# A change to a kernel

A Trainium2 kernel in Tile for eight cores. Each change is traced through the code before it is run; then its result is given, and at the end why.

## The inputs

From the reference program:

~~~python
D_MODEL = 1024
BATCH = 1
SEQ = 512
DEPTH = 1
FOX_HEADS = 8
FOX_HEAD_DIM = 64
FOX_WIDTH = FOX_HEADS * FOX_HEAD_DIM
Q_BLOCK = 128
SSD_HEADS = 8
SSD_HEAD_DIM = 64
SSD_WIDTH = SSD_HEADS * SSD_HEAD_DIM
SSD_GROUPS = 2
SSD_STATE = 64
SSD_CONV = 4
SSD_CHUNK = 128
SSD_CONV_DIM = SSD_WIDTH + 2 * SSD_GROUPS * SSD_STATE
S5_GROUP = 16
S5_WIDTH = 512
S5_GROUPS = S5_WIDTH // S5_GROUP
S5_STATE = 64
D_FF = 2816
FFN_CONV = 3
N_BRANCH = 3
BRANCH_WIDTH = 512
ALPHA = (2 * DEPTH) ** 0.25
BETA = (8 * DEPTH) ** -0.25
LN_EPS = 1e-5
RMS_EPS = 1e-5
D_IN_PROJ = 3 * FOX_WIDTH + FOX_HEADS + SSD_WIDTH + SSD_CONV_DIM + SSD_HEADS + S5_WIDTH + N_BRANCH * D_MODEL
kernel_name = "fox_ssd_s5_gated_hybrid_deepnorm"
_first_inputs = setup_float32
_narrow_inputs = setup_float32
~~~

The reference program's inputs, by name, type and shape, before any split over the cores:

~~~text
x: bfloat16 [1, 512, 1024]
w_in: bfloat16 [1, 1024, 6416]
fox_f_bias: bfloat16 [1, 8]
ssd_conv_w: bfloat16 [1, 4, 768]
ssd_conv_b: bfloat16 [1, 768]
ssd_dt_bias: bfloat16 [1, 8]
ssd_a_log: bfloat16 [1, 8]
ssd_d: bfloat16 [1, 8]
ssd_norm_w: bfloat16 [1, 512]
s5_a_re: bfloat16 [1, 32, 64]
s5_a_im: bfloat16 [1, 32, 64]
s5_b_re: bfloat16 [1, 32, 64, 16]
s5_b_im: bfloat16 [1, 32, 64, 16]
s5_c_re: bfloat16 [1, 32, 16, 64]
s5_c_im: bfloat16 [1, 32, 16, 64]
s5_log_step: bfloat16 [1, 32]
s5_d: bfloat16 [1, 512]
s5_w_glu: bfloat16 [1, 512, 512]
s5_b_glu: bfloat16 [1, 512]
w_branch: bfloat16 [1, 3, 512, 1024]
b_gate: bfloat16 [1, 3, 1024]
w_out: bfloat16 [1, 1024, 1024]
ln1_g: bfloat16 [1, 1024]
ln1_b: bfloat16 [1, 1024]
ffn_w_up: bfloat16 [1, 1024, 5632]
ffn_conv_w: bfloat16 [1, 3, 5632]
ffn_conv_b: bfloat16 [1, 5632]
ffn_w_down: bfloat16 [1, 2816, 1024]
ln2_g: bfloat16 [1, 1024]
ln2_b: bfloat16 [1, 1024]
~~~

## The kernel

This version passes the check below. Parts that the changes do not touch are left out, as marked.

~~~python
import math
import ml_dtypes
import numpy as np
import concourse.bass as bass
from concourse import mybir
F32 = mybir.dt.float32
BF = mybir.dt.bfloat16
A = mybir.AluOpType
AF = mybir.ActivationFunctionType
AX = mybir.AxisListType
ALL8 = ("core_a", "core_b", "hbm")
GROUPS = [list(range(8))]
O_Q, O_K, O_V, O_F, O_Z, O_X, O_DT, O_U, O_G = 0, 512, 1024, 1536, 1544, 2056, 2824, 2832, 3344
DFF = 2816
ALPHA = 2.0 ** 0.25
MAGIC = 12582912.0
def input_shard_spec():
    return {
        "fox_f_bias": (None, ALL8),
        "ssd_dt_bias": (None, ALL8),
        "ssd_a_log": (None, ALL8),
        "ssd_d": (None, ALL8),
# ... lines 23 to 34 left out
def _const_table():
# ... lines 36 to 40 left out
    dvec = np.tile(np.arange(9), (128, 1))
    cvec = np.tile(np.arange(64), (128, 1))
    sgn = np.where(p < 64, 1.0, -1.0)[:, None]
    gmask = np.stack([(p // 16 == g) for g in range(4)], 1)
# ... lines 45 to 50 left out
def kernel(tc, ins, outs):
    nc = tc.nc
    V, S, G, T, Y = nc.vector, nc.scalar, nc.gpsimd, nc.tensor, nc.sync
    out = outs[0][0]
    x, w_in = ins["x"][0], ins["w_in"][0]
    pid = nc.partition_id()
# ... lines 57 to 61 left out
    ET = mybir.EngineType
    with st:
# ... lines 64 to 72 left out
        TAGS = {"xs": "big_a", "ro": "big_a", "ncm": "big_b", "rx": "big_b"}
        def tl(shape, dt, name):
            if name in W32:
                return sb.tile(shape, dt, name=name, tag="w32", bufs=14)
            if name in W16:
                return sb.tile(shape, dt, name=name, tag="w16", bufs=8)
            if name in TAGS:
                return sb.tile(shape, dt, name=name, tag=TAGS[name])
            return sb.tile(shape, dt, name=name)
        def ps(dt=F32, n=512):
            return pp.tile([128, n], dt, name="ps", tag="ps", bufs=6)
        def acc():
            return pp.tile([128, 512], F32, name="acc", tag="acc", bufs=2)
# ... lines 86 to 92 left out
        w3 = w_in.rearrange("(k p) c -> p k c", p=128)
        w_fd = tl([128, 8, 2], BF, "w_fd")
        wall = sb.tile([128, 7, 8, 128], BF, name="wall", tag="big16a")
        w_uc, w_xb, w_qk, w_vz = [wall[:, i] for i in range(4)]
        w_g = [wall[:, 4 + r] for r in range(3)]
        grp = pid // 4
        colb = tl([128, 21], BF, "colb")
        brow = tl([1, 3, 64], BF, "brow")
        m8 = tl([128, 8], F32, "m8")
        cw = ins["ssd_conv_w"][0].rearrange("k c -> c k")
        cb = ins["ssd_conv_b"]
        one = lambda n: ins[n][0].rearrange("(c o) -> c o", o=1)
        def wcol(q, dst, off, n=64):
            q.dma_start(out=dst, in_=w3[:, :, bass.ds(off, n)])
        V.memset(colb[:], 0.0)
        with nc.allow_non_contiguous_dma(reason="small parameters"):
            S.dma_start(out=ct[:], in_=ctab[:, :])
            G.dma_start(out=ls[:], in_=ins["s5_log_step"][0].partition_broadcast(128))
            Y.dma_start(out=xs[:, 0, :], in_=xr[:, 0, :])
            Y.dma_start(out=xs[:, 1, :], in_=xr[:, 1, :])
            for i, nm in enumerate(("s5_a_re", "s5_a_im")):
                S.dma_start(out=sar[:, i], in_=ins[nm][0].unsqueeze(1).to_broadcast([4, 2, 64]))
            for i, off in enumerate((O_F, O_DT)):
                S.dma_start(out=w_fd[:, :, i:i + 1], in_=w3[:, :, bass.ds(off + pid, 1)])
            G.dma_start(out=colb[0:64, 0:1], in_=ins["fox_f_bias"][0].partition_broadcast(64))
            G.dma_start(out=colb[64:128, 0:1], in_=ins["ssd_dt_bias"][0].partition_broadcast(64))
            Y.dma_start(out=xs[:, 2, :], in_=xr[:, 2, :])
            Y.dma_start(out=xs[:, 3, :], in_=xr[:, 3, :])
            G.dma_start(out=colb[:, 1:2], in_=ins["ssd_a_log"][0].partition_broadcast(128))
            G.dma_start(out=colb[64:128, 13:17], in_=cw[bass.ds(640 + grp * 64, 64), :])
            G.dma_start(out=colb[0:64, 9:13], in_=cw[bass.ds(pid * 64, 64), :])
            G.dma_start(out=colb[64:128, 9:13], in_=cw[bass.ds(512 + grp * 64, 64), :])
            wcol(Y, w_uc[:, :, 0:64], O_U + pid * 64)
            wcol(Y, w_uc[:, :, 64:128], O_X + 640 + grp * 64)
            wcol(Y, w_xb[:, :, 0:64], O_X + pid * 64)
            wcol(Y, w_xb[:, :, 64:128], O_X + 512 + grp * 64)
            for i, nm in enumerate(("s5_b_re", "s5_b_im")):
                G.dma_start(out=b1[64 * i:64 * i + 64], in_=ins[nm][0].rearrange("g n h -> n g h"))
            G.dma_start(out=brow[:, 0, :], in_=cb[:, bass.ds(pid * 64, 64)])
            G.dma_start(out=brow[:, 1:3, :], in_=cb[:, 512:768].rearrange("o (t s) -> o t s", t=2)[:, :, bass.ds(grp * 64, 64)])
            wcol(Y, w_qk[:, :, 0:64], O_Q + pid * 64)
            wcol(Y, w_qk[:, :, 64:128], O_K + pid * 64)
            for i, nm in enumerate(("s5_c_re", "s5_c_im")):
                Y.dma_start(out=cn1[:, i, :], in_=ins[nm][0].rearrange("g h n -> (g h) n"))
            wcol(Y, w_vz[:, :, 0:64], O_V + pid * 64)
            wcol(Y, w_vz[:, :, 64:128], O_Z + pid * 64)
            G.dma_start(out=colb[0:64, 5:6], in_=one("s5_d"))
            G.dma_start(out=colb[0:64, 2:3], in_=ins["ssd_d"][0].partition_broadcast(64))
            for r in range(3):
                wcol(Y, w_g[r], O_G + r * 1024 + pid * 128, 128)
            Y.dma_start(out=colb[:, 6:9], in_=ins["b_gate"][0].rearrange("r d -> d r"))
            Y.dma_start(out=colb[64:128, 3:4], in_=one("ssd_norm_w"))
            Y.dma_start(out=colb[:, 17:21], in_=ins["s5_b_glu"][0].rearrange("(q a) -> q a", a=4))
            Y.dma_start(out=m8[:], in_=mtab[bass.ds(pid, 1), :].partition_broadcast(128))
        wg = tl([128, 4, 512], BF, "wg")
        Y.dma_start(out=wg[:], in_=ins["s5_w_glu"][0].rearrange("(q a) c -> q a c", a=4))
        wab = tl([128, 3, 4, 128], BF, "wab")
        Y.dma_start(out=wab[:], in_=ins["w_branch"][0].rearrange("b (q a) c -> q b a c", a=4))
        wo = tl([128, 8, 1024], BF, "wo")
        Y.dma_start(out=wo[:], in_=ins["w_out"][0].rearrange("(k p) c -> p k c", p=128))
        xres = tl([128, 512], BF, "xres")
        for h in range(2):
            Y.dma_start(out=xres[64 * h:64 * h + 64], in_=x[bass.ds(pid * 64, 64), 512 * h:512 * h + 512])
        lnp = tl([128, 4, 512], BF, "lnp")
        for i, nm in enumerate(("ln1_g", "ln1_b", "ln2_g", "ln2_b")):
            for h in range(2):
                Y.dma_start(out=lnp[64 * h:64 * h + 64, i, :],
                            in_=ins[nm][0, 512 * h:512 * h + 512].partition_broadcast(64))
        MS = (128, 128, 96)
        fcr = tl([4, 2, 352], BF, "fcr")
        for h in range(2):
            Y.dma_start(out=fcr[0:3, h, :], in_=ins["ffn_conv_w"][0][:, bass.ds(DFF * h + pid * 352, 352)])
            Y.dma_start(out=fcr[3:4, h, :], in_=ins["ffn_conv_b"][:, bass.ds(DFF * h + pid * 352, 352)])
        wu = tl([128, 8, 704], BF, "wu")
        wu3 = ins["ffn_w_up"][0].rearrange("(k p) c -> p k c", p=128)
        wdv = ins["ffn_w_down"][0].rearrange("(r c) d -> c r d", r=8)
        wdt = [None] * 3
        def load_down(m, wt=None):
            wdt[m] = sb.tile([128, 8, 1024], BF, name=f"wd{m}", tag=("wd0", "big16a", "big16b")[m])
            if wt is None:
                Y.dma_start(out=wdt[m][0:MS[m]], in_=wdv[128 * m:128 * m + MS[m]])
                return
            with tc.issue_after(wt.ins):
                G.dma_start(out=wdt[m][0:MS[m]], in_=wdv[128 * m:128 * m + MS[m]])
        for h in range(2):
            Y.dma_start(out=wu[:, :, 352 * h:352 * h + 352], in_=wu3[:, :, bass.ds(DFF * h + pid * 352, 352)])
        load_down(0)
        def cst(i):
            return ct[:, offs[i][0]:offs[i][1]]
        idb, mask_t, mask_q, pairb, dvec, cvec, sgnb, nsgnb, gmaskb = [cst(i) for i in range(9)]
        oneb = tl([128, 512], BF, "oneb")
        V.memset(oneb[:], 1.0)
        def keep_warm(n):
            wps = ps()
            for _ in range(n):
                T.matmul(wps[:], lhsT=oneb[:, 0:128], rhs=oneb[:], start=True, stop=True)
        keep_warm(5)
        nhalf = tl([128, 4], F32, "nhalf")
# ... lines 191 to 195 left out
        onesr = tl([128, 512], F32, "onesr")
# ... lines 197 to 201 left out
        dec = tl([128, 4, 64], F32, "dec")
# ... lines 203 to 205 left out
        V.tensor_copy(sg6[:], ct[:, offs[6][0]:offs[8][1]])
        sgn, nsgn, gmask = sg6[:, 0:1], sg6[:, 1:2], sg6[:, 2:6]
        xtg = sb.tile([128, 16, 512], BF, name="xtg", tag="big16b")
        xT = xtg[:, 0:8, :]
        tg = xtg[0:64, 8:16, :].rearrange("p (g y) l -> p g (y l)", g=4)
        def xt_pe(b):
            tp = ps(BF, 1024)
            for k in range(8):
                T.transpose(tp[:, k * 128:k * 128 + 128], xs[:, b, k * 128:k * 128 + 128], idb)
            return tp[:].rearrange("p (k r) -> p k r", k=8)
        def xt_copy(b, tv):
            V.tensor_copy(xT[:, 0:4, b * 128:b * 128 + 128], tv[:, 0:4, :])
            S.copy(xT[:, 4:8, b * 128:b * 128 + 128], tv[:, 4:8, :])
        def frac(dst, src, tmp):
            V.tensor_scalar(tmp, src, MAGIC, MAGIC, op0=A.add, op1=A.subtract)
            V.tensor_tensor(dst, src, tmp, op=A.subtract)
        step = tl([128, 4], F32, "step")
        S.activation(step[:], ls[:], AF.Exp)
        tv0 = xt_pe(0)
        sps = ps(BF, 1024)
        for i in range(2):
            T.transpose(sps[:, 4 * i:4 * i + 4], sar[:, i].rearrange("g t n -> g (t n)"), idb[0:4, 0:4])
# ... lines 228 to 232 left out
        tv3 = xt_pe(3)
# ... lines 234 to 245 left out
        mag = tl([128, 4, 9], F32, "mag")
# ... lines 247 to 252 left out
        xt_copy(2, tv2)
        S.activation(mag[:], tmp_m[:], AF.Exp)
        frac(t8[:], t8[:], tq[:])
        ang = tl([128, 2, 292], F32, "ang")
        angt = tl([128, 2, 292], F32, "angt")
        a_s = ang[:, 1, 0:36].rearrange("p (g d) -> p g d", g=4)
        a_c = ang[:, 1, 36:292].rearrange("p (g c) -> p g c", g=4)
        w_fdr = tl([128, 8, 128], BF, "w_fdr")
        def rep(i):
            V.tensor_copy(w_fdr[:, :, 64 * i:64 * i + 64], w_fd[:, :, i:i + 1].to_broadcast([128, 8, 64]))
        rep(0)
        xt_copy(3, tv3)
        rep(1)
        na = tl([128, 1], F32, "na")
        S.activation(na[:], colb[:, 1:2], AF.Exp)
        def proj(w):
            o = ps()
            for k in range(8):
                T.matmul(o[:], lhsT=w[:, k, :], rhs=xT[:, k, :], start=(k == 0), stop=(k == 7))
            return o
        fd = proj(w_fdr)
        V.tensor_tensor(a_s, turn[:].unsqueeze(2).to_broadcast([128, 4, 9]), dv_b, op=A.mult)
        V.tensor_tensor(a_c, t8[:].unsqueeze(2).to_broadcast([128, 4, 64]),
                        cvec.unsqueeze(1).to_broadcast([128, 4, 64]), op=A.mult)
# ... lines 277 to 284 left out
        V.tensor_tensor(den, t0, t1, op=A.add)
        V.reciprocal(den, den)
        V.tensor_scalar(na[:], na[:], -1.0, None, op0=A.mult)
        V.tensor_copy(dec[:], mag[:, :, 8:9].to_broadcast([128, 4, 64]))
        V.memset(dec[:, :, 0:1], 0.0)
        sp = tl([128, 512], F32, "sp")
        S.activation(sp[:], fd[:], AF.Softplus, scale=nsgn, bias=sb0[:])
        uc = proj(w_uc)
        dgx = tl([128, 4, 128], BF, "dgx")
        dgc = tl([128, 4, 64], BF, "dgc")
        V.tensor_tensor(dgc[64:128], idb[64:128, 64:128].unsqueeze(1).to_broadcast([64, 4, 64]),
                        colb[64:128, 13:17].unsqueeze(2).to_broadcast([64, 4, 64]), op=A.mult)
        V.tensor_tensor(dgx[:], idb.unsqueeze(1).to_broadcast([128, 4, 128]),
                        colb[:, 9:13].unsqueeze(2).to_broadcast([128, 4, 128]), op=A.mult)
        junk = tl([1, 2], F32, "junk")
        S.activation(junk[:], nhalf[0:1, 0:2], AF.Silu)
        cs = tl([128, 2, 292], F32, "cs")
        S.activation(cs[:], ang[:], AF.Sin, scale=6.283185)
        COS, SIN = cs[:, 0, 36:292], cs[:, 1, 36:292]
        cum = tl([128, 512], F32, "cum")
        V.tensor_tensor_scan(cum[:], onesr[:], sp[:], 0.0, op0=A.mult, op1=A.add)
        cfb = tl([128, 512], F32, "cfb")
        ab = tl([128, 512], F32, "ab")
        for h in range(2):
            sl = slice(64 * h, 64 * h + 64)
# ... lines 310 to 314 left out
        for i in range(4):
            G.tensor_tensor(ncm[:, i, 128 * i:128 * i + 128], cfb[:, 128 * i:128 * i + 128], mask_q, op=A.add)
            if i > 0:
                G.tensor_copy(ncm[:, i, 0:128 * i], cfb[:, 0:128 * i])
        ucb = tl([128, 512], BF, "ucb")
        S.copy(ucb[:], uc[:])
        u = ucb[0:64]
        xb = proj(w_xb)
        xbb = tl([128, 512], BF, "xbb")
        S.copy(xbb[:], xb[:])
        def conv(lhs, src, m, b0):
            o = ps()
            T.matmul(o[0:m, :], lhsT=lhs[:, 3, :], rhs=src, start=True, stop=False, skip_group_check=True)
            for k in (1, 2, 3):
                T.matmul(o[0:m, k:512], lhsT=lhs[:, 3 - k, :], rhs=src[:, 0:512 - k], start=False, stop=False,
                         skip_group_check=True)
            T.matmul(o[0:m, :], lhsT=brow[0:1, b0:b0 + m // 64, :].rearrange("o t c -> o (t c)"), rhs=oneb[0:1, :],
                     start=False, stop=True, skip_group_check=True)
            return o
        cps = ps(BF, 1024)
        T.transpose(cps[:, 0:64], cn1[:].rearrange("p t n -> p (t n)"), idb[0:64, 0:64])
        T.transpose(cps[0:64, 64:128], cn1[:, 1, :], idb[0:64, 0:64])
        T.transpose(cps[64:128, 64:128], cn1[:, 0, :], idb[0:64, 0:64])
        cc = conv(dgc[64:128], ucb[64:128], 64, 2)
        qk = proj(w_qk)
        c2 = tl([64, 512], BF, "c2")
        bm2 = tl([64, 512], BF, "bm2")
        xs2 = tl([64, 512], BF, "xs2")
        S.activation(c2[:], cc[0:64, :], AF.Silu)
        b2s = tl([128, 4, 16], F32, "b2s")
        V.tensor_scalar(b2s[0:64], b1[64:128], -1.0, None, op0=A.mult)
        V.tensor_copy(b2s[64:128], b1[0:64])
        PQ = tl([128, 2, 4, 9], F32, "PQ")
        V.tensor_tensor(PQ[:], cs[:, :, 0:36].rearrange("p t (g d) -> p t g d", g=4),
                        mag[:].unsqueeze(1).to_broadcast([128, 2, 4, 9]), op=A.mult)
        p1, q1 = PQ[:, 0, :, 1], PQ[:, 1, :, 1]
        V.tensor_scalar(nre, p1, -1.0, None, op0=A.add)
        V.tensor_tensor(t1, q1, aim[:], op=A.mult)
# ... lines 353 to 355 left out
        V.tensor_tensor(t0, t0, t1, op=A.add)
        V.tensor_tensor(t2, t2, t3, op=A.subtract)
        V.tensor_tensor(kre, t0, den, op=A.mult)
        V.tensor_tensor(kim, t2, den, op=A.mult)
        kre_b = kre.unsqueeze(2).to_broadcast([128, 4, 16])
        kim_b = kim.unsqueeze(2).to_broadcast([128, 4, 16])
        bb = tl([128, 2, 4, 16], F32, "bb")
# ... lines 363 to 368 left out
        V.tensor_tensor(bb[:, 1], bb[:, 1], tb[:, 1], op=A.subtract)
        bad = tl([128, 8, 4, 16], BF, "bad")
        bt1 = tl([128, 8, 4, 16], F32, "bt1")
        bt2 = tl([128, 8, 4, 16], F32, "bt2")
        def dgh(ap):
            return ap.rearrange("p g d -> p d g")[:, 0:8, :].unsqueeze(3).to_broadcast([128, 8, 4, 16])
        def bgh(ap):
            return ap.unsqueeze(1).to_broadcast([128, 8, 4, 16])
        V.tensor_tensor(bt1[:], dgh(PQ[:, 0]), bgh(bb[:, 0]), op=A.mult)
        V.tensor_tensor(bt2[:], dgh(PQ[:, 1]), bgh(bb[:, 1]), op=A.mult)
        V.tensor_copy(bbp[:].rearrange("p (g x) -> p g x", x=80)[:, :, 0:16], bb[:, 0])
        V.tensor_tensor(bad[:], bt1[:], bt2[:], op=A.add)
        c12 = tl([128, 2, 64], F32, "c12")
        V.tensor_scalar(c12[:, 0], cps[:, 0:64], sgn, None, op0=A.mult)
# ... lines 383 to 385 left out
        for (dst, i) in ((ct1, 0), (ct2, 1)):
            G.tensor_tensor(dst[:], PQ[:, i].unsqueeze(3).to_broadcast([128, 4, 9, 16]),
                            c12[:, i].rearrange("p (g h) -> p g h", g=4).unsqueeze(2).to_broadcast([128, 4, 9, 16]),
                            op=A.mult)
        am = tl([128, 4, 128], F32, "am")
        G.tensor_tensor(am[:], ab[:].rearrange("p (b l) -> p b l", b=4),
                        mask_t.unsqueeze(1).to_broadcast([128, 4, 128]), op=A.add)
        cx = conv(dgx, xbb[:], 128, 0)
        qT = tl([64, 512], BF, "qT")
        kT = tl([64, 512], BF, "kT")
        S.activation(qT[:], qk[0:64, :], AF.Copy, scale=-0.125)
        S.copy(kT[:], qk[64:128, :])
        tps = ps(BF, 1024)
        for d in range(8):
            T.transpose(tps[0:64, d * 128:d * 128 + 128], bad[:, d].rearrange("p g h -> p (g h)"), idb)
        tsb = tl([64, 1024], BF, "tsb")
        S.copy(tsb[:], tps[0:64, :])
        S.activation(xs2[:], cx[0:64, :], AF.Silu)
        S.activation(bm2[:], cx[64:128, :], AF.Silu)
        cp = ps()
        for b in range(4):
            T.matmul(cp[:, b:b + 1], lhsT=ab[64:65, b * 128:b * 128 + 128], rhs=onesr[64:65, 0:1], start=True, stop=True)
            T.matmul(cp[:, 4 + b:5 + b], lhsT=sp[64:65, b * 128:b * 128 + 128], rhs=onesr[64:65, 0:1], start=True, stop=True)
        sc = tl([128, 8], F32, "sc")
        V.tensor_scalar(sc[:, 0:4], cp[:, 0:4], -1.0, None, op0=A.mult)
        V.tensor_copy(sc[:, 4:8], cp[:, 4:8])
        mns, lgs = [], []
        def fox_s(i):
            n = 128 * (i + 1)
            sp_i = ps()
            T.matmul(sp_i[:, 0:n], lhsT=qT[:, i * 128:i * 128 + 128], rhs=kT[:, 0:n], start=True, stop=True)
            lg = tl([128, 512], F32, f"lg{i}")
            mn = tl([128, 1], F32, f"mn{i}")
            V.tensor_tensor_reduce(lg[:, 0:n], sp_i[:, 0:n], ncm[:, i, 0:n], 1.0, 3.0e38, op0=A.add, op1=A.min, accum_out=mn[:])
            lgs.append(lg)
            mns.append(mn)
        for g in range(4):
            V.tensor_scalar(tg[:, g, :], tsb[:], gmask[0:64, g:g + 1], None, op0=A.mult)
        for i in range(4):
            fox_s(i)
        vz = proj(w_vz)
        sz = tl([128, 512], F32, "sz")
        S.activation(sz[64:128], vz[64:128, :], AF.Silu)
        vT = tl([64, 512], BF, "vT")
        S.copy(vT[:], vz[0:64, :])
        cav = ca[:].rearrange("p (g x) -> p g x", x=592)[:, :, 0:576].rearrange("p g (d k) -> p g d k", k=64)
        V.tensor_tensor(cav[:, :, :, 0:16], ct1[:], ct2[:], op=A.add)
        hb = tl([128, 7], F32, "hb")
        V.tensor_scalar(hb[:, 0:3], colb[:, 6:9], 0.5, None, op0=A.mult)
        V.tensor_scalar(hb[:, 3:7], colb[:, 17:21], 0.5, None, op0=A.mult)
        tgt = []
        def gate(r):
            gp = proj(w_g[r])
            t = tl([128, 512], BF, f"tgate{r}")
            S.activation(t[:], gp[:], AF.Tanh, scale=0.5, bias=hb[:, r:r + 1])
            tgt.append(t)
        u3 = u.rearrange("p (c j) -> p c j", j=8)
        xps = ps()
        for g in range(4):
            for j in range(8):
                d = 7 - j
                T.matmul(xps[:, g * 64:g * 64 + 64], lhsT=tg[:, g, d * 128:d * 128 + 128], rhs=u3[:, :, j],
                         start=(j == 0), stop=(j == 7))
        pbs, rss_ = [], []
        for i in range(4):
            n = 128 * (i + 1)
            pb = tl([128, 512], BF, f"pb{i}")
            rs = tl([128, 1], F32, f"rs{i}")
            S.activation(pb[:, 0:n], lgs[i][:, 0:n], AF.Exp, scale=-1.0, bias=mns[i][:], accum_out=rs[:])
            pbs.append(pb)
            rss_.append(rs)
        def CA(g, d0, d1=None):
            d1 = d0 + 1 if d1 is None else d1
            return ca[:, g * 576 + d0 * 64:g * 576 + d1 * 64]
        kps = ps()
        for g in range(4):
            T.matmul(kps[0:64, :], lhsT=bbp[:, g * 64:g * 64 + 64], rhs=CA(g, 0, 8), start=(g == 0), stop=(g == 3))
        gate(0)
        sinc = tl([128, 256], F32, "sinc")
        V.tensor_copy(sinc[0:64], SIN[64:128])
        V.tensor_copy(sinc[64:128], SIN[0:64])
        dd = tl([64, 1], F32, "dd")
        V.tensor_copy(dd[:], colb[0:64, 5:6])
        r1 = tl([128, 256], F32, "r1")
        r2 = tl([128, 256], F32, "r2")
        gs = tl([128, 256], F32, "gs")
        V.tensor_tensor(r1[:], xps[:, 0:256], COS, op=A.mult)
        V.tensor_tensor(r2[0:64], xps[64:128, 0:256], SIN[0:64], op=A.mult)
        V.scalar_tensor_tensor(r2[64:128], xps[0:64, 0:256], -1.0, SIN[64:128], op0=A.mult, op1=A.mult)
        V.tensor_tensor(r1[:], r1[:], r2[:], op=A.add)
        kt = tl([64, 8, 64], BF, "kt")
# ... lines 477 to 479 left out
        dgs = [None] * 4
        def fox_norm(i):
            V.reciprocal(rss_[i][:], rss_[i][:])
            dgs[i] = tl([128, 128], BF, f"dg{i}")
            V.tensor_scalar(dgs[i][:], idb, rss_[i][:], None, op0=A.mult)
# ... lines 485 to 487 left out
        V.tensor_tensor(h1[:], gs[:], COS, op=A.mult)
        V.scalar_tensor_tensor(h2[0:64], gs[64:128], -1.0, sinc[64:128], op0=A.mult, op1=A.mult)
        V.tensor_tensor(h2[64:128], gs[0:64], sinc[0:64], op=A.mult)
        fox_norm(1)
        V.tensor_tensor(hp[:, :, 1:64], h1[:].rearrange("p (g c) -> p g c", g=4)[:, :, 0:63],
                        h2[:].rearrange("p (g c) -> p g c", g=4)[:, :, 0:63], op=A.add)
        vps = ps(BF, 1024)
        for b in range(4):
            T.transpose(vps[:, 256 + b * 64:320 + b * 64], xs2[:, b * 128:b * 128 + 128], idb[0:64, 0:64])
        for b in range(4):
            T.transpose(vps[:, b * 64:b * 64 + 64], vT[:, b * 128:b * 128 + 128], idb[0:64, 0:64])
        yps = acc()
        y3 = yps[0:64, :].rearrange("p (c j) -> p c j", j=8)
        for d in range(8):
            T.matmul(y3[:, :, d:8], lhsT=kt[:, d, :], rhs=u3[:, :, 0:8 - d], start=(d == 0), stop=False, skip_group_check=True)
        xdt = tl([128, 4, 64], BF, "xdt")
        V.tensor_tensor(xdt[:], vps[:, 256:512].rearrange("p (b c) -> p b c", b=4),
                        sc[:, 4:8].unsqueeze(2).to_broadcast([128, 4, 64]), op=A.mult)
        vn = tl([128, 4, 64], BF, "vn")
        S.copy(vn[:], vps[:, 0:256].rearrange("p (b c) -> p b c", b=4))
        es = []
        def decay(j):
            n = 512 - 128 * j
            e = tl([128, 512], F32, f"e{j}")
            S.activation(e[:, 0:128], am[:, j, :], AF.Exp, bias=sc[:, j:j + 1])
            if j < 3:
                S.activation(e[:, 128:n], ab[:, j * 128 + 128:512], AF.Exp, bias=sc[:, j:j + 1])
            es.append(e)
        gps, mts = [], []
        def ssd_g(j):
            n = 512 - 128 * j
            gp = ps()
            T.matmul(gp[:, 0:n], lhsT=bm2[:, j * 128:j * 128 + 128], rhs=c2[:, j * 128:512], start=True, stop=True)
            gps.append(gp)
        def ssd_m(j):
            n = 512 - 128 * j
            mt = tl([128, 512], BF, f"mt{j}")
            V.tensor_tensor(mt[:, 0:n], gps[j][:, 0:n], es[j][:, 0:n], op=A.mult)
            mts.append(mt)
        dsk = tl([64, 64], BF, "dsk")
        dsc = tl([64, 1], F32, "dsc")
        V.tensor_copy(dsc[:], colb[0:64, 2:3])
        V.tensor_scalar(dsk[:], idb[0:64, 0:64], dsc[:], None, op0=A.mult)
        ys = acc()
        T.matmul(ys[64:128, :], lhsT=dsk[:], rhs=xs2[:], start=True, stop=False, skip_group_check=True)
        def ssd_y(j):
            n = 512 - 128 * j
            T.matmul(ys[64:128, j * 128:512], lhsT=xdt[:, j, :], rhs=mts[j][:, 0:n], start=False, stop=(j == 3),
                     skip_group_check=True)
        for j in range(4):
            decay(j)
            ssd_g(j)
        for g in range(4):
            for j in range(8):
                T.matmul(y3[:, :, j], lhsT=CA(g, j + 1), rhs=hp[:, g, :], start=False, stop=(g == 3 and j == 7),
                         skip_group_check=True)
        for j in range(4):
            ssd_m(j)
# ... lines 546 to 556 left out
        PAT = dict(repeat="R (p a) f -> S (R p) a f", sizes={"a": 4})
# ... lines 558 to 564 left out
        pts_ = []
        def fox_t(i):
            n = 128 * (i + 1)
            pt = ps()
            for j in range(i + 1):
                T.matmul(pt[:, j * 128:j * 128 + 128], lhsT=pbs[i][:, j * 128:j * 128 + 128], rhs=dgs[i][:], start=True, stop=True)
            pts = tl([128, 512], BF, f"pts{i}")
            if i % 2 == 0:
                S.copy(pts[:, 0:n], pt[:, 0:n])
            else:
                V.tensor_copy(pts[:, 0:n], pt[:, 0:n])
            pts_.append(pts)
        def pv(i):
            for j in range(i + 1):
                T.matmul(ya[0:64, i * 128:i * 128 + 128], lhsT=vn[:, j, :], rhs=pts_[i][:, j * 128:j * 128 + 128],
                         start=(j == 0), stop=(j == i))
# ... lines 581 to 596 left out
        eya = tl([64, 512], BF, "eya")
        S.copy(eya[:], ya[0:64, :])
        i2 = c.remote_dma_broadcast_einops(rb[0][:], eya[:], remote_sem=c.sems[2], **PAT)
        c.wait_inc(c.sems[2], i2, acquire=[rb[0][:]])
        gate(1)
        rsm = tl([128, 4, 8], F32, "rsm")
        rsr = tl([128, 4], F32, "rsr")
        nwc = tl([128, 1], F32, "nwc")
        V.tensor_copy(nwc[64:128], colb[64:128, 3:4])
        V.tensor_tensor(rsm[:], rss[:].rearrange("p r b -> p b r"), m8[:].unsqueeze(1).to_broadcast([128, 4, 8]), op=A.mult)
        V.tensor_reduce(rsr[:], rsm[:], axis=AX.X, op=A.add)
        V.tensor_scalar(rsr[:], rsr[:], 1.0 / 256, 1e-5, op0=A.mult, op1=A.add)
        G.tensor_tensor(rsr[:], rsr[:], nhalf[:], op=A.pow)
        rsx = tl([128, 4, 64], BF, "rsx")
        V.tensor_copy(rsx[:], rsr[:].unsqueeze(2).to_broadcast([128, 4, 64]))
        rbp = ps()
        for b in range(4):
            T.matmul(rbp[64:128, b * 128:b * 128 + 128], lhsT=rsx[:, b, :], rhs=idb, start=True, stop=True)
        eyb = tl([128, 512], BF, "eyb")
        V.scalar_tensor_tensor(eyb[64:128], yg[64:128], nwc[64:128], rbp[64:128, :], op0=A.mult, op1=A.mult)
        i3 = c.remote_dma_broadcast_einops(rb[1][:], eyb[64:128], remote_sem=c.sems[3], **PAT)
        wt = c.wait_inc(c.sems[3], i3, acquire=[rb[1][:]])
        cx1.__exit__(None, None, None)
        gate(2)
        eyc = tl([128, 4, 512], BF, "eyc")
        for a in range(4):
            gl = ps()
            for k in range(4):
                T.matmul(gl[:], lhsT=wg[:, k, :].rearrange("p (q a) -> p a q", a=4)[:, a, :], rhs=rgy[:, k, :],
                         start=(k == 0), stop=(k == 3))
            tgl = tl([128, 512], BF, f"tgl{a}")
            S.activation(tgl[:], gl[:], AF.Tanh, scale=0.25, bias=hb[:, 3 + a:4 + a])
            V.scalar_tensor_tensor(eyc[:, a, :], tgl[:], 1.0, rgy[:, a, :], op0=A.add, op1=A.mult)
        V.tensor_scalar(wab[:, 2], wab[:, 2], 0.25, None, op0=A.mult)
# ... lines 631 to 652 left out
        with tc.collective(replica_groups=GROUPS, shared_outs=[rm[:]], sems=1) as c:
            i0 = c.remote_dma_broadcast_einops(rm[:], mg[:], remote_sem=c.sems[0], rearrange="R p S f -> S p R f")
            wt = c.wait_inc(c.sems[0], i0, acquire=[rm[:]])
        load_down(1, wt)
        mo = acc()
# ... lines 658 to 664 left out
        V.scalar_tensor_tensor(yr[:], mo[:], 0.5, ax[:], op0=A.mult, op1=A.add)
        def layernorm(src, gi, dst, tag):
            bs = tl([128, 6], F32, f"bs{tag}")
            mv = tl([128, 4], F32, f"mv{tag}")
# ... lines 669 to 690 left out
        with tc.collective(replica_groups=GROUPS, shared_outs=[rx[:]], sems=1) as c:
            i0 = c.remote_dma_broadcast_einops(rx[:], x1t[:], remote_sem=c.sems[0], repeat="R p f -> S p R f")
            wt = c.wait_inc(c.sems[0], i0, acquire=[rx[:]])
        load_down(2, wt)
        rx5 = rx[:].rearrange("p r (b h t) -> p r b h t", b=4, h=2)
# ... lines 696 to 740 left out
~~~

## The check

Each version is built for the chip and then run in the instruction-level simulator with its race detector on. The run must end, and the outputs must be finite and agree with the reference within bounds. A version can fail by a data race, a semaphore race, a deadlock, NaN or inf, wrong values, a read of memory that it has not written, or a refusal by the build. The simulator fills memory that was never written with NaN and refuses most reads of bytes that still belong to an earlier tile. Tile gives a tile its slot at its first write; tiles of one tag take their slots in the order in which the code first writes them, while other ready work may be reordered; a deadlock over slots is found when the kernel is built.

## Change 1, to the kernel above

~~~diff
--- before.py
+++ after.py
@@ -97,10 +97,9 @@
         w_g = [wall[:, 4 + r] for r in range(3)]
         grp = pid // 4
         colb = tl([128, 21], BF, "colb")
-        brow = tl([1, 3, 64], BF, "brow")
+        cbb = tl([128, 2], BF, "cbb")
         m8 = tl([128, 8], F32, "m8")
         cw = ins["ssd_conv_w"][0].rearrange("k c -> c k")
-        cb = ins["ssd_conv_b"]
         one = lambda n: ins[n][0].rearrange("(c o) -> c o", o=1)
         def wcol(q, dst, off, n=64):
             q.dma_start(out=dst, in_=w3[:, :, bass.ds(off, n)])
@@ -128,16 +127,18 @@
             wcol(Y, w_xb[:, :, 64:128], O_X + 512 + grp * 64)
             for i, nm in enumerate(("s5_b_re", "s5_b_im")):
                 G.dma_start(out=b1[64 * i:64 * i + 64], in_=ins[nm][0].rearrange("g n h -> n g h"))
-            G.dma_start(out=brow[:, 0, :], in_=cb[:, bass.ds(pid * 64, 64)])
-            G.dma_start(out=brow[:, 1:3, :], in_=cb[:, 512:768].rearrange("o (t s) -> o t s", t=2)[:, :, bass.ds(grp * 64, 64)])
+            cbc = ins["ssd_conv_b"][0].rearrange("(c o) -> c o", o=1)
+            G.dma_start(out=cbb[0:64, 1:2], in_=cbc[bass.ds(640 + grp * 64, 64), :])
+            G.dma_start(out=cbb[0:64, 0:1], in_=cbc[bass.ds(pid * 64, 64), :])
+            G.dma_start(out=cbb[64:128, 0:1], in_=cbc[bass.ds(512 + grp * 64, 64), :])
+            wcol(Y, w_vz[:, :, 0:64], O_V + pid * 64)
+            wcol(Y, w_vz[:, :, 64:128], O_Z + pid * 64)
             wcol(Y, w_qk[:, :, 0:64], O_Q + pid * 64)
             wcol(Y, w_qk[:, :, 64:128], O_K + pid * 64)
             for i, nm in enumerate(("s5_c_re", "s5_c_im")):
                 Y.dma_start(out=cn1[:, i, :], in_=ins[nm][0].rearrange("g h n -> (g h) n"))
-            wcol(Y, w_vz[:, :, 0:64], O_V + pid * 64)
-            wcol(Y, w_vz[:, :, 64:128], O_Z + pid * 64)
             G.dma_start(out=colb[0:64, 5:6], in_=one("s5_d"))
-            G.dma_start(out=colb[0:64, 2:3], in_=ins["ssd_d"][0].partition_broadcast(64))
+            G.dma_start(out=colb[64:128, 2:3], in_=ins["ssd_d"][0].partition_broadcast(64))
             for r in range(3):
                 wcol(Y, w_g[r], O_G + r * 1024 + pid * 128, 128)
             Y.dma_start(out=colb[:, 6:9], in_=ins["b_gate"][0].rearrange("r d -> d r"))
@@ -148,6 +149,10 @@
         Y.dma_start(out=wg[:], in_=ins["s5_w_glu"][0].rearrange("(q a) c -> q a c", a=4))
         wab = tl([128, 3, 4, 128], BF, "wab")
         Y.dma_start(out=wab[:], in_=ins["w_branch"][0].rearrange("b (q a) c -> q b a c", a=4))
+        wu = tl([128, 8, 704], BF, "wu")
+        wu3 = ins["ffn_w_up"][0].rearrange("(k p) c -> p k c", p=128)
+        for h in range(2):
+            Y.dma_start(out=wu[:, :, 352 * h:352 * h + 352], in_=wu3[:, :, bass.ds(DFF * h + pid * 352, 352)])
         wo = tl([128, 8, 1024], BF, "wo")
         Y.dma_start(out=wo[:], in_=ins["w_out"][0].rearrange("(k p) c -> p k c", p=128))
         xres = tl([128, 512], BF, "xres")
@@ -163,8 +168,6 @@
         for h in range(2):
             Y.dma_start(out=fcr[0:3, h, :], in_=ins["ffn_conv_w"][0][:, bass.ds(DFF * h + pid * 352, 352)])
             Y.dma_start(out=fcr[3:4, h, :], in_=ins["ffn_conv_b"][:, bass.ds(DFF * h + pid * 352, 352)])
-        wu = tl([128, 8, 704], BF, "wu")
-        wu3 = ins["ffn_w_up"][0].rearrange("(k p) c -> p k c", p=128)
         wdv = ins["ffn_w_down"][0].rearrange("(r c) d -> c r d", r=8)
         wdt = [None] * 3
         def load_down(m, wt=None):
@@ -174,9 +177,6 @@
                 return
             with tc.issue_after(wt.ins):
                 G.dma_start(out=wdt[m][0:MS[m]], in_=wdv[128 * m:128 * m + MS[m]])
-        for h in range(2):
-            Y.dma_start(out=wu[:, :, 352 * h:352 * h + 352], in_=wu3[:, :, bass.ds(DFF * h + pid * 352, 352)])
-        load_down(0)
         def cst(i):
             return ct[:, offs[i][0]:offs[i][1]]
         idb, mask_t, mask_q, pairb, dvec, cvec, sgnb, nsgnb, gmaskb = [cst(i) for i in range(9)]
@@ -213,7 +213,10 @@
             for k in range(8):
                 T.transpose(tp[:, k * 128:k * 128 + 128], xs[:, b, k * 128:k * 128 + 128], idb)
             return tp[:].rearrange("p (k r) -> p k r", k=8)
-        def xt_copy(b, tv):
+        def xt_copy(b, tv, whole=False):
+            if whole:
+                V.tensor_copy(xT[:, :, b * 128:b * 128 + 128], tv)
+                return
             V.tensor_copy(xT[:, 0:4, b * 128:b * 128 + 128], tv[:, 0:4, :])
             S.copy(xT[:, 4:8, b * 128:b * 128 + 128], tv[:, 4:8, :])
         def frac(dst, src, tmp):
@@ -259,10 +262,10 @@
         a_c = ang[:, 1, 36:292].rearrange("p (g c) -> p g c", g=4)
         w_fdr = tl([128, 8, 128], BF, "w_fdr")
         def rep(i):
-            V.tensor_copy(w_fdr[:, :, 64 * i:64 * i + 64], w_fd[:, :, i:i + 1].to_broadcast([128, 8, 64]))
+            S.copy(w_fdr[:, :, 64 * i:64 * i + 64], w_fd[:, :, i:i + 1].to_broadcast([128, 8, 64]))
         rep(0)
-        xt_copy(3, tv3)
         rep(1)
+        xt_copy(3, tv3, True)
         na = tl([128, 1], F32, "na")
         S.activation(na[:], colb[:, 1:2], AF.Exp)
         def proj(w):
@@ -285,22 +288,27 @@
         V.tensor_tensor(den, t0, t1, op=A.add)
         V.reciprocal(den, den)
         V.tensor_scalar(na[:], na[:], -1.0, None, op0=A.mult)
-        V.tensor_copy(dec[:], mag[:, :, 8:9].to_broadcast([128, 4, 64]))
-        V.memset(dec[:, :, 0:1], 0.0)
+        G.tensor_copy(dec[:], mag[:, :, 8:9].to_broadcast([128, 4, 64]))
+        G.memset(dec[:, :, 0:1], 0.0)
         sp = tl([128, 512], F32, "sp")
         S.activation(sp[:], fd[:], AF.Softplus, scale=nsgn, bias=sb0[:])
         uc = proj(w_uc)
         dgx = tl([128, 4, 128], BF, "dgx")
         dgc = tl([128, 4, 64], BF, "dgc")
-        V.tensor_tensor(dgc[64:128], idb[64:128, 64:128].unsqueeze(1).to_broadcast([64, 4, 64]),
+        G.tensor_tensor(dgc[64:128], idb[64:128, 64:128].unsqueeze(1).to_broadcast([64, 4, 64]),
                         colb[64:128, 13:17].unsqueeze(2).to_broadcast([64, 4, 64]), op=A.mult)
-        V.tensor_tensor(dgx[:], idb.unsqueeze(1).to_broadcast([128, 4, 128]),
+        G.tensor_tensor(dgx[:], idb.unsqueeze(1).to_broadcast([128, 4, 128]),
                         colb[:, 9:13].unsqueeze(2).to_broadcast([128, 4, 128]), op=A.mult)
         junk = tl([1, 2], F32, "junk")
         S.activation(junk[:], nhalf[0:1, 0:2], AF.Silu)
         cs = tl([128, 2, 292], F32, "cs")
         S.activation(cs[:], ang[:], AF.Sin, scale=6.283185)
         COS, SIN = cs[:, 0, 36:292], cs[:, 1, 36:292]
+        sinc = tl([128, 256], F32, "sinc")
+        G.tensor_copy(sinc[0:64], SIN[64:128])
+        G.tensor_copy(sinc[64:128], SIN[0:64])
+        cbf = tl([128, 2], F32, "cbf")
+        G.tensor_copy(cbf[:], cbb[:])
         cum = tl([128, 512], F32, "cum")
         V.tensor_tensor_scan(cum[:], onesr[:], sp[:], 0.0, op0=A.mult, op1=A.add)
         cfb = tl([128, 512], F32, "cfb")
@@ -322,25 +330,32 @@
         xb = proj(w_xb)
         xbb = tl([128, 512], BF, "xbb")
         S.copy(xbb[:], xb[:])
-        def conv(lhs, src, m, b0):
+        def conv(lhs, src, m):
             o = ps()
             T.matmul(o[0:m, :], lhsT=lhs[:, 3, :], rhs=src, start=True, stop=False, skip_group_check=True)
             for k in (1, 2, 3):
-                T.matmul(o[0:m, k:512], lhsT=lhs[:, 3 - k, :], rhs=src[:, 0:512 - k], start=False, stop=False,
+                T.matmul(o[0:m, k:512], lhsT=lhs[:, 3 - k, :], rhs=src[:, 0:512 - k], start=False, stop=(k == 3),
                          skip_group_check=True)
-            T.matmul(o[0:m, :], lhsT=brow[0:1, b0:b0 + m // 64, :].rearrange("o t c -> o (t c)"), rhs=oneb[0:1, :],
-                     start=False, stop=True, skip_group_check=True)
             return o
         cps = ps(BF, 1024)
         T.transpose(cps[:, 0:64], cn1[:].rearrange("p t n -> p (t n)"), idb[0:64, 0:64])
         T.transpose(cps[0:64, 64:128], cn1[:, 1, :], idb[0:64, 0:64])
         T.transpose(cps[64:128, 64:128], cn1[:, 0, :], idb[0:64, 0:64])
-        cc = conv(dgc[64:128], ucb[64:128], 64, 2)
-        qk = proj(w_qk)
+        cc = conv(dgc[64:128], ucb[64:128], 64)
+        vz = proj(w_vz)
         c2 = tl([64, 512], BF, "c2")
         bm2 = tl([64, 512], BF, "bm2")
-        xs2 = tl([64, 512], BF, "xs2")
-        S.activation(c2[:], cc[0:64, :], AF.Silu)
+        xs2 = tl([128, 512], BF, "xs2")
+        S.activation(c2[:], cc[0:64, :], AF.Silu, bias=cbf[0:64, 1:2])
+        cx = conv(dgx, xbb[:], 128)
+        S.activation(xs2[64:128], cx[0:64, :], AF.Silu, bias=cbf[0:64, 0:1])
+        S.activation(bm2[:], cx[64:128, :], AF.Silu, bias=cbf[64:128, 0:1])
+        sz = tl([128, 512], F32, "sz")
+        S.activation(sz[64:128], vz[64:128, :], AF.Silu)
+        vT = tl([64, 512], BF, "vT")
+        S.copy(vT[:], vz[0:64, :])
+        xsd = tl([128, 512], BF, "xsd")
+        G.tensor_tensor(xsd[64:128], xs2[64:128], sp[64:128], op=A.mult)
         b2s = tl([128, 4, 16], F32, "b2s")
         V.tensor_scalar(b2s[0:64], b1[64:128], -1.0, None, op0=A.mult)
         V.tensor_copy(b2s[64:128], b1[0:64])
@@ -375,7 +390,7 @@
         def bgh(ap):
             return ap.unsqueeze(1).to_broadcast([128, 8, 4, 16])
         V.tensor_tensor(bt1[:], dgh(PQ[:, 0]), bgh(bb[:, 0]), op=A.mult)
-        V.tensor_tensor(bt2[:], dgh(PQ[:, 1]), bgh(bb[:, 1]), op=A.mult)
+        G.tensor_tensor(bt2[:], dgh(PQ[:, 1]), bgh(bb[:, 1]), op=A.mult)
         V.tensor_copy(bbp[:].rearrange("p (g x) -> p g x", x=80)[:, :, 0:16], bb[:, 0])
         V.tensor_tensor(bad[:], bt1[:], bt2[:], op=A.add)
         c12 = tl([128, 2, 64], F32, "c12")
@@ -390,25 +405,21 @@
         am = tl([128, 4, 128], F32, "am")
         G.tensor_tensor(am[:], ab[:].rearrange("p (b l) -> p b l", b=4),
                         mask_t.unsqueeze(1).to_broadcast([128, 4, 128]), op=A.add)
-        cx = conv(dgx, xbb[:], 128, 0)
+        tps = ps(BF, 1024)
+        for d in range(8):
+            T.transpose(tps[0:64, d * 128:d * 128 + 128], bad[:, d].rearrange("p g h -> p (g h)"), idb)
+        qk = proj(w_qk)
+        tsb = tl([64, 1024], BF, "tsb")
+        S.copy(tsb[:], tps[0:64, :])
         qT = tl([64, 512], BF, "qT")
         kT = tl([64, 512], BF, "kT")
         S.activation(qT[:], qk[0:64, :], AF.Copy, scale=-0.125)
         S.copy(kT[:], qk[64:128, :])
-        tps = ps(BF, 1024)
-        for d in range(8):
-            T.transpose(tps[0:64, d * 128:d * 128 + 128], bad[:, d].rearrange("p g h -> p (g h)"), idb)
-        tsb = tl([64, 1024], BF, "tsb")
-        S.copy(tsb[:], tps[0:64, :])
-        S.activation(xs2[:], cx[0:64, :], AF.Silu)
-        S.activation(bm2[:], cx[64:128, :], AF.Silu)
         cp = ps()
         for b in range(4):
             T.matmul(cp[:, b:b + 1], lhsT=ab[64:65, b * 128:b * 128 + 128], rhs=onesr[64:65, 0:1], start=True, stop=True)
-            T.matmul(cp[:, 4 + b:5 + b], lhsT=sp[64:65, b * 128:b * 128 + 128], rhs=onesr[64:65, 0:1], start=True, stop=True)
-        sc = tl([128, 8], F32, "sc")
+        sc = tl([128, 4], F32, "sc")
         V.tensor_scalar(sc[:, 0:4], cp[:, 0:4], -1.0, None, op0=A.mult)
-        V.tensor_copy(sc[:, 4:8], cp[:, 4:8])
         mns, lgs = [], []
         def fox_s(i):
             n = 128 * (i + 1)
@@ -419,15 +430,9 @@
             V.tensor_tensor_reduce(lg[:, 0:n], sp_i[:, 0:n], ncm[:, i, 0:n], 1.0, 3.0e38, op0=A.add, op1=A.min, accum_out=mn[:])
             lgs.append(lg)
             mns.append(mn)
-        for g in range(4):
+        G.tensor_scalar(tg[:, 3, :], tsb[:], gmask[0:64, 3:4], None, op0=A.mult)
+        for g in range(3):
             V.tensor_scalar(tg[:, g, :], tsb[:], gmask[0:64, g:g + 1], None, op0=A.mult)
-        for i in range(4):
-            fox_s(i)
-        vz = proj(w_vz)
-        sz = tl([128, 512], F32, "sz")
-        S.activation(sz[64:128], vz[64:128, :], AF.Silu)
-        vT = tl([64, 512], BF, "vT")
-        S.copy(vT[:], vz[0:64, :])
         cav = ca[:].rearrange("p (g x) -> p g x", x=592)[:, :, 0:576].rearrange("p g (d k) -> p g d k", k=64)
         V.tensor_tensor(cav[:, :, :, 0:16], ct1[:], ct2[:], op=A.add)
         hb = tl([128, 7], F32, "hb")
@@ -446,6 +451,18 @@
                 d = 7 - j
                 T.matmul(xps[:, g * 64:g * 64 + 64], lhsT=tg[:, g, d * 128:d * 128 + 128], rhs=u3[:, :, j],
                          start=(j == 0), stop=(j == 7))
+        es = []
+        def decay(j):
+            n = 512 - 128 * j
+            e = tl([128, 512], F32, f"e{j}")
+            S.activation(e[:, 0:128], am[:, j, :], AF.Exp, bias=sc[:, j:j + 1])
+            if j < 3:
+                S.activation(e[:, 128:n], ab[:, j * 128 + 128:512], AF.Exp, bias=sc[:, j:j + 1])
+            es.append(e)
+        for j in range(4):
+            decay(j)
+        for i in range(4):
+            fox_s(i)
         pbs, rss_ = [], []
         for i in range(4):
             n = 128 * (i + 1)
@@ -460,10 +477,6 @@
         kps = ps()
         for g in range(4):
             T.matmul(kps[0:64, :], lhsT=bbp[:, g * 64:g * 64 + 64], rhs=CA(g, 0, 8), start=(g == 0), stop=(g == 3))
-        gate(0)
-        sinc = tl([128, 256], F32, "sinc")
-        V.tensor_copy(sinc[0:64], SIN[64:128])
-        V.tensor_copy(sinc[64:128], SIN[0:64])
         dd = tl([64, 1], F32, "dd")
         V.tensor_copy(dd[:], colb[0:64, 5:6])
         r1 = tl([128, 256], F32, "r1")
@@ -493,26 +506,16 @@
                         h2[:].rearrange("p (g c) -> p g c", g=4)[:, :, 0:63], op=A.add)
         vps = ps(BF, 1024)
         for b in range(4):
-            T.transpose(vps[:, 256 + b * 64:320 + b * 64], xs2[:, b * 128:b * 128 + 128], idb[0:64, 0:64])
+            T.transpose(vps[:, 256 + b * 64:320 + b * 64], xsd[64:128, b * 128:b * 128 + 128], idb[64:128, 64:128])
         for b in range(4):
             T.transpose(vps[:, b * 64:b * 64 + 64], vT[:, b * 128:b * 128 + 128], idb[0:64, 0:64])
         yps = acc()
         y3 = yps[0:64, :].rearrange("p (c j) -> p c j", j=8)
         for d in range(8):
             T.matmul(y3[:, :, d:8], lhsT=kt[:, d, :], rhs=u3[:, :, 0:8 - d], start=(d == 0), stop=False, skip_group_check=True)
-        xdt = tl([128, 4, 64], BF, "xdt")
-        V.tensor_tensor(xdt[:], vps[:, 256:512].rearrange("p (b c) -> p b c", b=4),
-                        sc[:, 4:8].unsqueeze(2).to_broadcast([128, 4, 64]), op=A.mult)
-        vn = tl([128, 4, 64], BF, "vn")
-        S.copy(vn[:], vps[:, 0:256].rearrange("p (b c) -> p b c", b=4))
-        es = []
-        def decay(j):
-            n = 512 - 128 * j
-            e = tl([128, 512], F32, f"e{j}")
-            S.activation(e[:, 0:128], am[:, j, :], AF.Exp, bias=sc[:, j:j + 1])
-            if j < 3:
-                S.activation(e[:, 128:n], ab[:, j * 128 + 128:512], AF.Exp, bias=sc[:, j:j + 1])
-            es.append(e)
+        vx = tl([128, 8, 64], BF, "vx")
+        S.copy(vx[:], vps[:, 0:512].rearrange("p (b c) -> p b c", b=8))
+        vn, xdt = vx[:, 0:4], vx[:, 4:8]
         gps, mts = [], []
         def ssd_g(j):
             n = 512 - 128 * j
@@ -524,18 +527,15 @@
             mt = tl([128, 512], BF, f"mt{j}")
             V.tensor_tensor(mt[:, 0:n], gps[j][:, 0:n], es[j][:, 0:n], op=A.mult)
             mts.append(mt)
-        dsk = tl([64, 64], BF, "dsk")
-        dsc = tl([64, 1], F32, "dsc")
-        V.tensor_copy(dsc[:], colb[0:64, 2:3])
-        V.tensor_scalar(dsk[:], idb[0:64, 0:64], dsc[:], None, op0=A.mult)
+        dsk = tl([128, 64], BF, "dsk")
+        G.tensor_tensor(dsk[64:128], idb[64:128, 64:128], colb[64:128, 2:3].to_broadcast([64, 64]), op=A.mult)
         ys = acc()
-        T.matmul(ys[64:128, :], lhsT=dsk[:], rhs=xs2[:], start=True, stop=False, skip_group_check=True)
+        T.matmul(ys[64:128, :], lhsT=dsk[64:128], rhs=xs2[64:128], start=True, stop=False, skip_group_check=True)
         def ssd_y(j):
             n = 512 - 128 * j
             T.matmul(ys[64:128, j * 128:512], lhsT=xdt[:, j, :], rhs=mts[j][:, 0:n], start=False, stop=(j == 3),
                      skip_group_check=True)
         for j in range(4):
-            decay(j)
             ssd_g(j)
         for g in range(4):
             for j in range(8):
@@ -598,6 +598,7 @@
         S.copy(eya[:], ya[0:64, :])
         i2 = c.remote_dma_broadcast_einops(rb[0][:], eya[:], remote_sem=c.sems[2], **PAT)
         c.wait_inc(c.sems[2], i2, acquire=[rb[0][:]])
+        gate(0)
         gate(1)
         rsm = tl([128, 4, 8], F32, "rsm")
         rsr = tl([128, 4], F32, "rsr")
@@ -617,6 +618,7 @@
         i3 = c.remote_dma_broadcast_einops(rb[1][:], eyb[64:128], remote_sem=c.sems[3], **PAT)
         wt = c.wait_inc(c.sems[3], i3, acquire=[rb[1][:]])
         cx1.__exit__(None, None, None)
+        load_down(0, wt)
         gate(2)
         eyc = tl([128, 4, 512], BF, "eyc")
         for a in range(4):
~~~

### Trace

1. Hunks in order.
 - `brow` [1,3,64] becomes `cbb` [128,2] BF, and `cb` goes.
 - The bias DMAs on G now fill three pieces of `cbb`; `w_vz` loads before `w_qk`; `ssd_d` goes to `colb[64:128, 2:3]`.
 - `wu` loads earlier; `load_down(0)` leaves the start.
 - `xt_copy` gains a whole form on V; `rep` moves to S; block 3 is copied whole, after `rep(1)`.
 - `dec`, `dgc`, `dgx` go to G; `sinc` is made earlier on G; new `cbf` [128,2] F32 is a copy of `cbb`.
 - `conv` loses its bias matmul; `vz` and `cx` come earlier; Silu takes bias from `cbf`; `xs2` is [128,512]; new `xsd`.
 - `bt2` goes to G. `tps` and `qk` are reordered, and `sc` is [128,4]. `tg[:,3]` goes to G.
 - `decay` comes before `fox_s`; `gate(0)` moves late; `xsd` transposes into `vps`; `vx` replaces `vn` and `xdt`; `dsk` moves to partitions 64-127; `load_down(0, wt)` follows `cx1`.

2. Who writes `cbb`? Three DMAs write it: `cbb[0:64, 1:2]`, `cbb[0:64, 0:1]`, `cbb[64:128, 0:1]`. The tile has 128 x 2 = 256 elements. The DMAs write 64 + 64 + 64 = 192. Partitions 64-127 of column 1 are 64 elements that none of these lines names.
 `V.memset(colb[:], 0.0)` covers `colb` only. There is no memset of `cbb`, and its name is new, so no left-out line of the earlier version can write it.

3. Who reads `cbb`? `G.tensor_copy(cbf[:], cbb[:])` reads all 256 elements. Partition 64, column 1 is read, and so on through partition 127. The order of that copy against the three DMAs is Tile's dependency, but no order supplies the missing 64 elements.
 Does anything use the copied garbage? The biases are `cbf[0:64, 1:2]`, `cbf[0:64, 0:1]`, and `cbf[64:128, 0:1]`. The bad quarter `cbf[64:128, 1:2]` has no printed consumer, so no output need be NaN. The read itself nevertheless takes place, over bytes that were never written. This is followed to the failure.

4. Are the bias values right otherwise? The old `brow` entries were channel pid*64, then 512 + grp*64, then 640 + grp*64. `cx` used the first two over its 128 rows, `cc` the third. The new columns match: column 0 has pid*64 on 0-63 and 512 + grp*64 on 64-127, column 1 has 640 + grp*64 on 0-63. Silu over scale * in + bias equals the former sum.

5. Does `conv` still accumulate properly without the last matmul? The first has `start=True` over columns 0-511 and sets the bits; k = 1, 2, 3 add on columns k-511; stop falls on k = 3. Nothing reads between.

6. Does `xsd` give the old `xdt`? `nsgn` scales rows 64-127 by +1 where `sgn` is -1, so `sp[64:128]` holds dt repeated over 64 rows. `xs2[64:128]` times it, transposed, is x*dt with time on the partitions. Columns 256-511 of `vps` become `vx[:, 4:8]`, which is `xdt`; columns 0-255 become `vn`. `dsk[64:128]` uses `colb[64:128, 2:3]`, now written by the `ssd_d` DMA, and unscaled `xs2[64:128]`. The operands agree in partition range.

7. Can the two transpose groups into `vps` collide? `xsd[64:128]` uses rows from 64 and `vT` rows from 0, and `vps` is one 2 KiB bank. The Trainium skill (PSUM) says that TensorE writes from different row tiles into one bank at once can collide, and leaves that to software. The earlier `conv` for `cc` already wrote one bank from `dgc[64:128]` and then from `brow[0:1]` at row 0, and that version ran clean in this check; that suggests, without proving it, that the check does not flag such a pair. It remains a possible fault, not a certain one. The operands and output ranges of the transposes are disjoint, and nothing accumulates.

8. Does the new order hang on slots? The `ps` tag has 6 buffers. `vz` has readers `sz` and `vT`; `cx` has its two Silu readers; `tps` has `tsb`; `qk` has `qT`, `kT` and then frees. Each reader needs only tiles first written earlier. The four `gps` are held until `ssd_m`, which also reads `es`, and `es` now exist before them.
 For the wide tiles W32 is left out. If `sz`, the four `es` and the four `lgs` all share it with `onesr`, `sp`, `cum`, `cfb`, `ab`, `bt1`, `bt2`, `am`, the count is 17 for 14 slots. `cfb` is freed by `ncm` and `bt1`, `bt2` by `bad`, none of which needs a `lgs` tile. No cycle shows.

9. Does the late `load_down(0, wt)` collide? Its tag `wd0` is its own; `big16a` and `big16b` stay with indices 1 and 2. `wt` is the last wait inside `cx1`, the same form as `load_down(1, wt)`. `wall` is read by `gate(0)` late, still before index 1 takes `big16a`.

10. Are the G operands legal? `dec`, `dgc`, `dgx`, `bt2`, `xsd`, `dsk`, `tg[:,3]` read and write SBUF only; none touches PSUM. `sinc` copies partitions 64-127 to 0-63 on G; the Trainium skill gives each GPSIMD core its own 16 partitions and does not say that such an offset copy is refused. `rep` on S reads a step-0 broadcast from SBUF, and the whole `xt_copy` reads PSUM on V, both legal memories. `sc[:, 4:8]` had its printed readers removed.

11. Weighing: the copy in step 3 reads 64 elements on partitions 64-127 that no line writes, on every schedule and core, early in the run. The row-tile question of step 7 and the offset copy of step 10 are only possible. The forecast is a stop at `G.tensor_copy(cbf[:], cbb[:])` on never-written memory; were it tolerated, the unused quarter would leave the outputs correct.

Verdict before the run: it reads memory that it has not written, or goes out of bounds (chance of passing: 10 in 100).

### Result

The version read memory that it had not written, or went out of bounds.

~~~text
concourse.bass_interp.WorkerFailure: Worker process crashed during simulation: 1 (exit code 1), 2 (exit code 1), 3 (exit code 1), 4 (exit code 1), 5 (exit code 1), 6 (exit code 1), 7 (exit code 1), 8 (exit code 1)
Worker 1 raised RuntimeError: Attempt to read data for sbuf tensor cbb_118 (id: 15) accessed memory that's partially uninitialized
(The other workers' errors are in this exception's `raised`, and on stderr.)
~~~

## Trying a fix

Steps 2 and 3 of the trace found this fault. The message's `cbb_118` is the tile `cbb`; "partially uninitialized" is the quarter `cbb[64:128, 1:2]`, which the full-tile `G.tensor_copy(cbf[:], cbb[:])` reads. A repair must write that quarter or leave it unread; a zero fill before the DMAs, as `colb` has, supplies it.

~~~diff
--- before.py
+++ after.py
@@ -105,4 +105,5 @@
             q.dma_start(out=dst, in_=w3[:, :, bass.ds(off, n)])
         V.memset(colb[:], 0.0)
+        V.memset(cbb[:], 0.0)
         with nc.allow_non_contiguous_dma(reason="small parameters"):
             S.dma_start(out=ct[:], in_=ctab[:, :])
~~~

The memset writes all 256 elements of `cbb` before the three DMAs in program order, so Tile orders each DMA after it and the copy reads only written bytes. It costs no new tile. The risk is a second fault that the early stop hid: the slot order of the wide tiles, whose list is left out, the reordered `ps` tiles, or the row tiles of `vps`. The trace found none of these certain. Chance of passing: 77 in 100.

The patched version failed with a data race.

~~~text
concourse.bass_interp.WorkerRaceCondition: Worker process crashed during simulation: 1 (exit code 1), 2 (exit code 1), 3 (exit code 1), 4 (exit code 1), 5 (exit code 1), 6 (exit code 1), 7 (exit code 1), 8 (exit code 1)
Worker 1 raised bass_rust.PsumBankConflict: PSUM bank conflict (core 0): PE WRITE(ps_593) and the earlier PE WRITE(ps_593) both use PSUM bank 2, partitions 0-31, and nothing orders them: the earlier instruction is PE instruction #300 and engine PE is only synchronized with PE instructions through #278. PSUM collision: two Tensor Engine matmuls from different row tiles (stationary operands at SBUF partitions 64 and 0, tiling mode 64x128) write the same PSUM bank quadrant (partitions 0-127 and 0-127) without ordering. The PE array runs different row tiles of one tiling mode concurrently; on trn2 [cut]
[cut]
~~~

### A second try, on top of the first

The first fault is gone: `cbb` is read without complaint, and a fault that it hid shows. Both writes go to `ps_593`, with stationary operands at partitions 64 and 0, 64 rows each, and outputs on partitions 0-127. Among the printed lines only `vps` fits: four transposes from `xsd[64:128]`, then four from `vT` at partition 0. This is step 7's pair. PE #300 is the earlier one; PE is synchronized through #278 only, and the later number is not shown. Change 1 moved the first group to row 64. Disjoint columns do not help, since both use bank 2. All eight need one row tile, or `vT` its own PSUM tile. Moving `vT` to partitions 64-127 keeps the single copy into `vx` and adds no slot. No other printed pair mixes 64-row tiles in one bank.

~~~diff
--- before.py
+++ after.py
@@ -354,6 +354,6 @@
         sz = tl([128, 512], F32, "sz")
         S.activation(sz[64:128], vz[64:128, :], AF.Silu)
-        vT = tl([64, 512], BF, "vT")
-        S.copy(vT[:], vz[0:64, :])
+        vT = tl([128, 512], BF, "vT")
+        S.copy(vT[64:128], vz[0:64, :])
         xsd = tl([128, 512], BF, "xsd")
         G.tensor_tensor(xsd[64:128], xs2[64:128], sp[64:128], op=A.mult)
@@ -510,5 +510,5 @@
             T.transpose(vps[:, 256 + b * 64:320 + b * 64], xsd[64:128, b * 128:b * 128 + 128], idb[64:128, 64:128])
         for b in range(4):
-            T.transpose(vps[:, b * 64:b * 64 + 64], vT[:, b * 128:b * 128 + 128], idb[0:64, 0:64])
+            T.transpose(vps[:, b * 64:b * 64 + 64], vT[64:128, b * 128:b * 128 + 128], idb[64:128, 64:128])
         yps = acc()
         y3 = yps[0:64, :].rearrange("p (c j) -> p c j", j=8)
~~~

All eight transposes now take 64 rows from partition 64, so they share one row tile and queue order suffices. The block `idb[64:128, 64:128]` is the identity that `xsd` already uses. `vT` keeps its 1024 bytes per partition, and the shift from 0 to 64 on S has the form of the `xs2` write. The risks are a left-out reader of `vT`, which is unlikely, and a further fault later in the run, in the late `load_down(0, wt)` or the left-out lines. Chance of passing: 82 in 100.

The patched version passed the check.

The first try ran the memset alone, and the first fault was gone; the shift of `vT` was tested only on top of it. The patched version was not run on a chip. The row-tile fault is cured, and the copy into `vx` stays single. The memset adds a write that the three DMAs follow. "All eight need one row tile, or `vT` its own PSUM tile" is too strict: a wait that orders the two groups would also keep them apart. That no left-out line reads `vT` was a guess.

## Why change 1 failed

The rule for `cbb` comes from the check's text: a copy that reads bytes that no instruction has written fails, whether or not the copied value is used. Before the change the bias sat in `brow`, whose two DMAs filled all three of its 64-element pieces. `colb` has unfilled parts too, and `V.memset(colb[:], 0.0)` covers them. No bias value that is used changes, so the memset satisfies the checker and does not correct a result. By the printed code a chip would copy stale bytes into a quarter of `cbf` that nothing reads.

The second fault has another rule. Two TensorE writes from different row tiles of one tiling mode may run at once, and queue order does not keep them apart in one PSUM bank and quadrant. The Trainium skill (PSUM) gives this as a collision on trn2 that software must prevent. Before the change both transpose groups into `vps` started at row 0, which protected them. With `vT` moved they share a row tile again.

The trace in hindsight. The forecast for change 1 was right. Steps 2 and 3 decided it.

Step 4's "Silu over scale * in + bias equals the former sum" holds, since scale is left at its default.

Step 7 named the second fault and rated it too low. Its inference, that the check "does not flag such a pair", is refuted by the run after the memset. The older pair that it relied on differs: `dgc[64:128]` has 64 rows and `brow[0:1]` one, so the two likely run in different tiling modes, while the detector's message speaks of row tiles of one mode.

Step 8 rested on the left-out W32 list: "the count is 17 for 14 slots" is conditional, and its named tiles do add to 17 (`sz`, four `es`, four `lgs`, eight others). The patched version passed, so no deadlock over slots was found.

Step 10's offset copy for `sinc` is in the patched version too, which passed.

To carry over. When a change packs small parameters into a new tile by partial DMAs, count the elements written against the elements of any whole-tile read, including a quarter whose copied value nothing uses. When it moves an operand to other partitions, compare the row tiles, that is the start partitions of the operands and the tiling mode, of all the TensorE writes that share its PSUM bank and quadrant and that only queue order separates.
